# A change to a kernel

A Trainium2 kernel in raw Bass. Each change is traced through the code before it is run; then its result is given, and at the end why.

## The inputs

From the reference program:

~~~python
D_MODEL = 1024
BATCH = 1
SEQ = 256
DEPTH = 1
DEC_BATCH = 8
DEC_SEQ = 1
PAST_LEN = 2048
PAGE_SIZE = 128
HG_HEADS = 8
HG_KEY = 128
HG_VAL = D_MODEL // HG_HEADS
HG_KW = HG_HEADS * HG_KEY
HG_VW = HG_HEADS * HG_VAL
HG_CHUNK = 32
POOL_WINDOWS = (2, 4, 8, 16)
POOL_GROUPS = 4
POOL_W = D_MODEL
POOL_GW = POOL_W // POOL_GROUPS
POOL_BUF = 15
N_EXPERTS = 32
TOP_K = 4
D_FF = D_MODEL
SWIGLU_LIMIT = 7.0
SWIGLU_ALPHA = 1.702
MOE_BLOCK = 128
PLE_DIM = 256
EPS = 1e-6
IN_COLS = 2 * HG_KW + 2 * HG_VW + POOL_W + 2 * D_MODEL
kernel_name = "hgrn2_pool_gated_moe_ple_step"
_drawn_inputs = setup_inputs
def setup_inputs(seed: int = 0) -> dict:
    key = jax.random.key(seed)
    ks = iter(jax.random.split(key, 32))
    def nrm(shape, scale):
        return scale * jax.random.normal(next(ks), shape, jnp.float32)
    def gain(shape):
        return 1.0 + nrm(shape, 0.05)
    return {
        "x_prompt": nrm((BATCH, SEQ, D_MODEL), 1.0),
        "x_sample": nrm((DEC_BATCH, DEC_SEQ, D_MODEL), 1.0),
        "p_prompt": nrm((DEPTH, BATCH, SEQ, PLE_DIM), 1.0),
        "p_sample": nrm((DEPTH, DEC_BATCH, DEC_SEQ, PLE_DIM), 1.0),
        "state_hgrn": nrm((DEPTH, DEC_BATCH, HG_HEADS, HG_KEY, HG_VAL), 0.5),
        "state_pool": nrm((DEPTH, DEC_BATCH, POOL_BUF, POOL_W), 1.0),
        "g_mix": gain((DEPTH, D_MODEL)),
        "w_in": nrm((DEPTH, D_MODEL, IN_COLS), D_MODEL ** -0.5),
        "hg_lb_logits": nrm((DEPTH + 1, HG_KW), 0.1),
        "hg_norm": gain((DEPTH, HG_VAL)),
        "w_pool": nrm((DEPTH, POOL_GROUPS, POOL_GW, POOL_GW), POOL_GW ** -0.5),
        "pool_scale": gain((DEPTH, POOL_W)),
        "w_out": nrm((DEPTH, D_MODEL, D_MODEL), D_MODEL ** -0.5),
        "g_ffn": gain((DEPTH, D_MODEL)),
        "w_router": nrm((DEPTH, D_MODEL, N_EXPERTS), D_MODEL ** -0.5),
        "b_router": nrm((DEPTH, N_EXPERTS), 0.01),
        "w_gate": nrm((DEPTH, N_EXPERTS, D_MODEL, D_FF), D_MODEL ** -0.5),
        "b_gate": nrm((DEPTH, N_EXPERTS, D_FF), 0.01),
        "w_up": nrm((DEPTH, N_EXPERTS, D_MODEL, D_FF), D_MODEL ** -0.5),
        "b_up": nrm((DEPTH, N_EXPERTS, D_FF), 0.01),
        "w_down": nrm((DEPTH, N_EXPERTS, D_FF, D_MODEL), D_FF ** -0.5),
        "b_down": nrm((DEPTH, N_EXPERTS, D_MODEL), 0.01),
        "g_ple": gain((DEPTH, D_MODEL)),
        "w_ple_gate": nrm((DEPTH, D_MODEL, D_MODEL), D_MODEL ** -0.5),
        "w_ple_proj": nrm((DEPTH, PLE_DIM, D_MODEL), PLE_DIM ** -0.5),
        "g_final": gain((D_MODEL,)),
    }
def setup_inputs(seed=0):
    import zlib
    import numpy as np
    out = dict(_drawn_inputs(seed))
    spreads = {}
    factors = {'b_gate': 8.0, 'b_up': 8.0, 'b_down': 8.0, 'g_ple': 7.31}
    for name, (base, spread) in spreads.items():
        noise = np.random.default_rng([zlib.crc32(name.encode()), seed]).standard_normal(out[name].shape)
        drawn = base * np.exp(spread * noise) if base else spread * noise
        out[name] = __import__('jax').numpy.asarray(drawn.astype(out[name].dtype))
    for name, factor in factors.items():
        out[name] = (out[name] * factor).astype(out[name].dtype)
    return out
~~~

## The kernel

This version passes the check below. Parts that the changes do not touch are left out, as marked.

~~~python
from contextlib import ExitStack
import numpy as np
import concourse.bass as bass
from concourse import mybir
F32 = mybir.dt.float32
I32 = mybir.dt.int32
U32 = mybir.dt.uint32
ALU = mybir.AluOpType
ACT = mybir.ActivationFunctionType
AX_X = mybir.AxisListType.X
P = 128
D = 1024
SEQ = 256
NS = 8
# ... lines 15 to 47 left out
def bank_jobs():
# ... lines 49 to 83 left out
    jobs += [(("rank",), 4, "v"), (("wT",), 5, "a")]
# ... lines 85 to 93 left out
def build(nc, x_prompt, x_sample, p_prompt, p_sample, state_hgrn, state_pool, g_mix, w_in,
# ... lines 95 to 100 left out
    drain_count, before = {}, {}
    seen, last = {"a": 0, "v": 0}, {}
    for name, bank, e in jobs:
        seen[e] += 1
        drain_count[name] = seen[e]
        before[name] = last.get(bank)
        last[bank] = name
    with ExitStack() as ctx:
        def sem(name):
            return ctx.enter_context(nc.semaphore(name))
        arena = ctx.enter_context(nc.sbuf_tensor("arena", [P, 53208], F32))
        bank = [ctx.enter_context(nc.psum_tensor(f"bank{n}", [P, HALF], F32)) for n in range(8)]
# ... lines 113 to 132 left out
        before_t = view(take(P), P)
        ones = view(take(P), P)
# ... lines 135 to 239 left out
        s_dve = sem("vector_step")
        s_act = sem("scalar_step")
        s_const = sem("constants_ready")
        s_x = [sem(f"x_tile{t}_loaded") for t in range(NT)]
        s_w0 = [sem(f"quarter{n}_of_first_chunk_loaded") for n in range(4)]
        s_w = [sem(f"w_in_slot{n}_loaded") for n in range(NSLOT)]
        names = ("gmix pscale gffnr lbin hgn br wr wpool s0 wout bufrows bias bdown wproj gple gfin ptok").split()
        ld = {n: sem(f"{n}_loaded") for n in names}
        s_rows = sem("normalised_rows_ready")
        s_sumsq = sem("squares_summed")
        s_sqs = sem("squares_of_sample_rows_summed")
        s_osq = sem("sample_output_rms_ready")
        s_lb = sem("lower_bound_ready")
        s_lbe = sem("lower_bound_exponentials")
        s_sig = sem("sigmoid_in_sbuf")
        s_tfull = sem("tmp_filled")
        s_fdone = sem("forget_gate_ready")
        s_prep = sem("hgrn_vector_step")
        s_prepa = sem("hgrn_scalar_step")
        s_sczero = sem("score_buffer_zeroed")
        s_gsg = sem("output_gate_sigmoid")
        s_gaf = sem("merge_gate_applied")
        s_flat = sem("sample_output_normalised")
        s_qm = sem("sample_queries_ready")
        s_vrows = sem("sample_values_in_dram")
        s_spread = [sem(f"sample_values_spread_{n}") for n in range(3)]
        s_snew = sem("new_sample_state")
        s_decay = sem("sample_state_decayed")
        s_snst = sem("sample_state_stored")
        s_merged = sem("merged_slice_ready")
        s_rt = sem("router_vector_step")
        s_rta = sem("router_exponentials")
        s_oh = sem("token_selectors_ready")
        s_ohw = sem("weighted_selectors_ready")
        s_used = sem("granule_used")
        s_gr = [sem(f"granule{g}_loaded") for g in range(RING)]
        s_twin = [sem(f"two_places{g}_loaded") for g in range(RING // 2)]
        s_half = [sem(f"first_half_of_last_piece{n}_loaded") for n in range(2)]
        s_ple = [sem(f"embedding_gate_weights{g}_loaded") for g in range(4)]
        s_yh = sem("first_half_of_last_output_in_psum")
        s_yhs = sem("first_half_of_last_output_in_sbuf")
        s_xTk = sem("turned_slice_times_gain_ready")
        s_xTg = sem("turned_x_without_last_pair_times_gain")
        s_ust = sem("pooling_rows_stored")
        s_pooled = sem("pooled_rows_ready")
        s_gate = sem("gate_sums_ready")
        s_up = sem("up_sums_ready")
        s_uph = sem("first_half_of_last_up_sums_ready")
        s_gclip = sem("gate_clipped")
        s_gsig = sem("gate_sigmoid_ready")
        s_uclip = sem("up_clipped")
        s_actr = sem("activation_ready")
        s_xg = sem("gathered_rows_in_psum")
        s_xe = sem("expert_input_ready")
        s_cT = sem("combine_matrix_in_psum")
        s_c = sem("combine_matrix_ready")
        s_aT = sem("activation_transposed")
        s_aTs = sem("activation_transposed_in_sbuf")
        s_y = sem("expert_output_in_psum")
        s_ys = sem("expert_output_in_sbuf")
        s_mix = sem("combined_slice_in_psum")
        s_mixed = sem("combined_slice_added_to_turned_x")
        s_esel = sem("expert_selector_ready")
        s_xs = sem("sample_rows_in_four_row_groups")
# ... lines 304 to 309 stand in the diff
        s_end = sem("experts_done")
        s_stst = sem("prompt_state_stored")
        s_dloop = sem("vector_step_in_expert")
        s_sq3 = sem("squares_before_gate_summed")
        s_r3 = sem("rms_before_gate_ready")
        s_xfin = sem("x_final")
        s_sqf = sem("final_squares_summed")
        s_fin = sem("final_rms_ready")
        s_xog = sem("final_rows_times_gain")
        s_yout = sem("y_ready")
        s_yout_a = sem("first_half_of_last_tile_ready")
        s_kept = sem("old_pool_rows_stored")
        s_out = sem("outputs_stored")
        n_out = [0]
        def fill_done(ins, name):
            ins.then_inc(filled, 1)
        def wait_filled(eng, name):
            eng.wait_ge(filled, order[name] + 1)
        def wait_drained(eng, name):
            eng.wait_ge(drained[drainer[name]], drain_count[name])
        def drain_done(ins, name):
            ins.then_inc(drained[drainer[name]], 1)
        def job_bank(name):
            return bank[jobs[order[name]][1]]
        def lanes(t):
            return slice(0, TS[t])
        def toks(t):
            return slice(t * P, t * P + TS[t])
        def every_fourth(a):
            return a.rearrange("r (g p j) -> r g p j", g=2, j=4)
        def by_fours(a):
            return a.rearrange("r (g j p) -> r g p j", g=2, j=4)
        def half_by_fours(a):
            return a.rearrange("r (j p) -> r p j", j=4)
        def half_every_fourth(a):
            return a.rearrange("r (p j) -> r p j", j=4)
        def halves(h):
            return slice(h * HALF, (h + 1) * HALF)
        def pieces(t):
            return range(2 if t < 2 else 4)
        def cols(t, n):
            return halves(n) if t < 2 else slice(n * 256, (n + 1) * 256)
        def piece(name):
            _, t, n = name
            return job_bank(name)[:, :] if t < 2 else job_bank(name)[32 * n:32 * n + NS, 0:256]
        def gate_cols(t, n):
            return slice(256 + 256 * n, 512 + 256 * n) if t == 1 and n > 0 else cols(t, n)
        def gate_piece(r, t, n):
            return job_bank(("pg" + r, t, n))[:, 0:256] if t == 1 and n > 0 else piece(("pg" + r, t, n))
        last_use = [("q", 3), ("q", 7), ("f", 3), ("f", 7), ("v", "s", 3), ("v", 1, 1),
                    ("gT", 3), ("gT", 7), ("gaT", 3), ("gaT", 7)]
        rows_of = state_pool.rearrange("o b j d -> (o b j) d")
        o_jobs = [("o", t, half) for t in range(2) for half in range(2)]
        def turned_bank(name, dst, copy):
            _, t, half = name
            n = TS[t]
            ks_ = slice(4 * half, 4 * half + 4) if t < 2 else slice(0, KD)
            src = job_bank(name)[:, 0:(ks_.stop - ks_.start) * n].rearrange("p (k t) -> p k t", t=n)
            copy(name, dst[:, ks_, toks(t)], src)
        OPENING, STEADY = (2, 3, 6, 7), (0, 1, 6, 7)
        def nth(at_):
            return at_ - sum(n < at_ for n in early)
        def place_of(at_):
            return (nth(at_) + len(early)) % RING
# ... lines 374 to 377 left out
        def _(sp):
# ... lines 379 to 381 left out
            for c, (_, col) in enumerate(W_CHUNKS):
                if c >= NSLOT:
                    wait_filled(sp, last_use[c - NSLOT])
                for n in range(4 if c == 0 else 0):
                    ks_ = slice(2 * n, 2 * n + 2)
# ... lines 387 to 403 left out
            def load_twins(i, e, count):
                for at_ in range(count):
# ... lines 406 to 481 left out
        def _(pool):
# ... lines 483 to 490 left out
            step(pool.memset(ones, 1.0))
            step(pool.memset(eps, EPS))
            pool.memset(stat, 0.0).then_inc(s_const, 1)
            step(pool.memset(before_t, 1.0))
            step(pool.affine_select(out=before_t, in_=before_t, compare_op=ALU.is_gt, fill=0.0, base=0,
# ... lines 496 to 553 left out
            for r in range(4):
                rows = slice(r * NE, (r + 1) * NE)
# ... lines 556 to 560 left out
            for r in range(4):
                rows = slice(r * NE, (r + 1) * NE)
                step(pool.tensor_copy(esel[rows].rearrange("p (e c) -> p e c", e=2),
                                      ident[rows, r * NE:r * NE + 2].unsqueeze(2).to_broadcast([NE, 2, CAP])))
            for r in range(4):
                rows = slice(r * NE, (r + 1) * NE)
# ... lines 567 to 593 left out
        def _(pe):
# ... lines 595 to 597 left out
            def turn_half_rows(tag, src, t, half, n_used=0):
# ... lines 599 to 607 left out
                fill_done(ins, name)
# ... lines 609 to 626 left out
            def chunk_step(kind, n, k, signal=None):
                w = w_slot[chunk_no[(kind, n)] % NSLOT]
                for t in range(2):
# ... lines 630 to 634 left out
                    if k == KD - 1:
                        fill_done(ins, name)
# ... lines 637 to 642 left out
            def turned_blocks(tag, kind, blocks):
                for c in blocks:
# ... lines 645 to 650 left out
                    fill_done(ins, name)
            def sample_rows(kind, chunks):
# ... lines 653 to 658 left out
                for k in range(KD):
                    for j in range(4):
# ... lines 661 to 663 left out
                        if k == KD - 1:
                            fill_done(ins, (kind, "s", j))
# ... lines 666 to 672 left out
            fill_done(pe.transpose(bank[7][:, 0:33], lgin[0:33, :], ident[0:33, 0:33]), ("lb",))
# ... lines 674 to 681 left out
            for k in range(KD):
                pe.wait_ge(s_w0[k // 2], 16)
                for h in range(4):
                    ins = pe.matmul(job_bank(("q", h))[:, 0:T], w_slot[0][:, k, h * P:(h + 1) * P], hT[:, k, :],
                                    start=(k == 0), stop=(k == KD - 1))
                    if k == KD - 1:
                        fill_done(ins, ("q", h))
            for kind in ("q", "f"):
                for h in range(4 if kind == "q" else 0, H):
# ... lines 691 to 697 left out
                    fill_done(ins, (kind, h))
# ... lines 699 to 710 left out
            for h in range(H):
                ins = pe.matmul(bank[7][0:NS, 2 * P + h:2 * P + h + 1], qk_s[:, h, :], ones[:, 0:1],
                                start=True, stop=True)
            fill_done(ins, ("os",))
# ... lines 715 to 717 left out
            for t in range(2):
                for half in range(2):
# ... lines 720 to 725 left out
                    fill_done(ins, name)
            for t in range(2):
                for half in range(2):
# ... lines 729 to 732 left out
                    fill_done(ins, name)
# ... lines 734 to 737 left out
            def state_steps(t, half):
                for c in range(4):
                    begin(("dS", t, half, c))
                for j in range(4):
                    hh = slice((4 * half + j) * P, (4 * half + j + 1) * P)
                    for c in range(4):
                        rr = slice(CH * c, CH * c + CH)
                        ins = pe.matmul(job_bank(("dS", t, half, c))[:, j * P:(j + 1) * P], ktok[rr, t, hh],
                                        v[rr, t, hh], start=True, stop=True)
                        if j == 3:
                            fill_done(ins, ("dS", t, half, c))
# ... lines 749 to 753 left out
            for t in range(2):
                for half in range(2):
# ... lines 756 to 772 left out
                    fill_done(ins, name)
# ... lines 774 to 776 left out
            for half in range(2):
# ... lines 778 to 782 left out
                fill_done(ins, name)
# ... lines 784 to 793 left out
            fill_done(ins, ("bo",))
# ... lines 795 to 801 left out
            for c in range(KD):
# ... lines 803 to 809 left out
                fill_done(ins, name)
# ... lines 811 to 815 left out
            def product(tag, t, src, w, slices=KD):
                if t < 2:
                    for half in range(2):
# ... lines 819 to 822 left out
                                            start=(k == 0), stop=(k == slices - 1))
                            if t == 0 and half == 0 and k == 0:
                                ins.then_inc(s_used, 4)
                        fill_done(ins, name)
                else:
                    begin((tag, 2, 0))
                    for k in range(slices):
                        pe.wait_ge(s_merged, k + 1)
                        for n in pieces(t):
                            ins = pe.matmul(piece((tag, 2, n)), src[:, k, toks(2)],
                                            quarter(w, k, n), start=(k == 0), stop=(k == slices - 1))
                            if k == slices - 1:
                                fill_done(ins, (tag, 2, n))
            product("x1", 2, mT, wout)
            product("x1", 0, mT, wout)
            def merge_product(half, ks):
                name = ("x1", 1, half)
                for k in ks:
                    if k == 0:
                        begin(name)
                    ins = pe.matmul(job_bank(name)[:, :], mT[:, k, toks(1)], wout[:, k, halves(half)],
                                    start=(k == 0), stop=(k == KD - 1))
                    if k == KD - 1:
                        fill_done(ins, name)
            def turn_x(t, half, n_used=0):
                for n in pieces(t)[2 * half:2 * half + 2] if t == 2 else (half,):
                    wait_drained(pe, ("x1", t, n))
                name, n = ("xq", t, half), TS[t]
                begin(name)
                for j, k in enumerate(range(4 * half, 4 * half + 4) if t < 2 else range(KD)):
                    if t == 2 and k == 4:
                        wait_drained(pe, ("x1", 2, 3))
                    ins = pe.transpose(job_bank(name)[:, j * n:(j + 1) * n], x[0:n, t, k * P:(k + 1) * P],
                                       ident[0:n, 0:n])
                    if j == 0 and n_used:
                        ins.then_inc(s_used, n_used)
                fill_done(ins, name)
            def logits(out, t, ks):
                for k in ks:
                    for c in (0, 32, 64, 96)[:1 if t < 2 else 4]:
                        ins = pe.matmul(out[c:c + TS[t], t * NE:(t + 1) * NE], hT[:, k, toks(t)], wr[:, k, :],
                                        start=(k == 0), stop=(k == KD - 1), skip_group_check=True)
                return ins
            merge_product(0, range(4))
            turn_x(2, 0)
            turn_x(0, 0)
            turn_x(0, 1)
            merge_product(0, range(4, KD))
            pe.wait_ge(ld["wr"], 16)
            begin(("lg", 0))
            wait_drained(pe, ("xq", 2, 0))
            logits(bank[0], 2, range(KD))
            wait_drained(pe, ("xq", 0, 1))
            fill_done(logits(bank[0], 0, range(KD)), ("lg", 0))
            merge_product(1, range(KD))
            def rank(t, lhs, rows, s, start, stop):
                return pe.matmul(bank[4][rows, t * NE:(t + 1) * NE], lhs, msk[lanes(s), s, :], start=start, stop=stop,
                                 skip_group_check=True)
            def count(s, start, stop):
                return pe.matmul(bank[4][0:8, 3 * NE:4 * NE], ones[lanes(s), 0:8], msk[lanes(s), s, :], start=start,
                                 stop=stop, skip_group_check=True)
            turn_x(1, 0, 6)
            begin(("rank",))
            pe.wait_ge(s_rt, 1)
# ... lines 887 to 917 stand in the diff
                    rows = slice(32 * r, 32 * r + NS)
                    pe.matmul(bank[OPENING[r]][:, j * P:(j + 1) * P], x[rows, 2, j * P:(j + 1) * P], oh[rows, 2, :],
                              start=False, stop=False, skip_group_check=True, tile_position=(32 * r, 0))
            def turn_weights():
                pe.wait_ge(s_rt, 4)
                begin(("wT",))
                for t in range(NT):
                    for r in range(4):
                        ins = pe.matmul(bank[5][r * NE:(r + 1) * NE, toks(t)], wdn[lanes(t), t, :],
                                        ident[lanes(t), lanes(t)], start=True, stop=True, tile_position=(0, r * NE))
                fill_done(ins, ("wT",))
            def down_bias(k):
                rows = slice(k // 4 * NE, (k // 4 + 1) * NE)
                pe.matmul(bank[4 + k % 4][:, 0:T], bias_dd[rows, k % 4:HALF:4], wT[rows, :], start=True,
                          stop=False, skip_group_check=True, tile_position=(rows.start, 0))
            def turn_x1(k):
                for t in range(NT):
                    pe.matmul(bank[4 + k % 4][:, toks(t)], x[lanes(t), t, k * P:(k + 1) * P], ident[lanes(t), lanes(t)],
                              start=(t == 0), stop=False, skip_group_check=True)
            def turn_embeddings():
                pe.wait_ge(ld["ptok"], 32)
                for k in range(2):
                    begin(("pT", k))
                    for t in range(NT):
                        ins = pe.transpose(job_bank(("pT", k))[:, toks(t)], ptok[lanes(t), t, k * P:(k + 1) * P],
                                           ident[lanes(t), lanes(t)])
                    fill_done(ins, ("pT", k))
            def hp(one):
                return slice(CAP * one, CAP * one + CAP)
            def gather(ks, banks, signal=None, n_used=1):
                for k in ks:
                    for t in range(2):
                        ins = pe.matmul(bank[banks[k // 2]][:, (k % 2) * P:(k % 2 + 1) * P], x[:, t, k * P:(k + 1) * P], oh[:, t, :],
                                        start=(k % 2 == 0 and t == 0), stop=False, skip_group_check=True)
                        if signal and k == 0 and t == 0:
                            ins.then_inc(signal, n_used)
            def gather_samples(halves_, banks):
                for j in range(2):
                    for r in [r for half in halves_ for r in (2 * half, 2 * half + 1)]:
                        rows = slice(32 * r, 32 * r + NS)
                        ins = pe.matmul(bank[banks[r]][:, j * P:(j + 1) * P], x[rows, 2, j * P:(j + 1) * P], oh[rows, 2, :],
                                        start=False, stop=True, skip_group_check=True, tile_position=(32 * r, 0))
                        if j == 1 and r % 2 == 1:
                            ins.then_inc(s_xg, 1)
            def turn_half(out, src, c):
                for j in range(4):
                    k = 4 * c + j
                    ins = pe.transpose(out[c][:, j * P:(j + 1) * P], src[:, k * P:(k + 1) * P], ident)
                return ins
            def project(t, n):
                name = ("pp", t, n)
                begin(name)
                for k in range(2):
                    for j in ((n,) if t < 2 else range(4)):
                        ins = pe.matmul(piece(("pp", t, j)), pT[k][:, toks(t)], wproj[:, k, cols(t, j)],
                                        start=(k == 0), stop=(k == 1))
                        if k == 1:
                            fill_done(ins, ("pp", t, j))
            def pair(i0, n, opening=False, late=False, biased=False, last=False, project_tiles=False, alone=False, twins=False,
                     next_twins=False):
                i = i0 + n
                n_used = 2 if twins else 1
                def granules(m, g, n=n, twins=twins):
                    for one in range(2):
# ... lines 982 to 1025 left out
                                    k = 2 * g + j
                                    for one in range(2):
                                        ins = pe.matmul(out[c][hp(one), :],
                                                        src[:, k * P + CAP * one:k * P + CAP * one + CAP],
                                                        w[one][:, j, halves(c)], start=False, stop=(k == KD - 1))
                                        if c == 1 and j == 1 and one == 0:
                                            ins.then_inc(s_used, n_used)
                                if c == 0:
                                    ins.then_inc(s_uph, 1)
                            continue
                        halved = last and (m, g) == (2, 3)
                        if halved:
                            w = [gran[(2 * NGRAN * PER - 2 + one) % RING] for one in range(2)]
                            for one in range(2):
                                pe.wait_ge(s_half[one], 16)
                        else:
                            w = list(granules(m, g))
                        for j in range(2):
                            if halved and j == 1:
                                w = list(granules(m, g))
                            k = 2 * g + j
                            for c in range(2):
                                if halved and j == 1 and c == 1:
                                    ins.then_inc(s_yh, 1)
                                for one in range(2):
                                    ins = pe.matmul(out[c][hp(one), :],
                                                    src[:, k * P + CAP * one:k * P + CAP * one + CAP],
                                                    w[one][:, j, halves(c)], start=(first and k == 0),
                                                    stop=(k == KD - 1))
                                    if m == 1 and k == 0 and c == 0 and one == 0:
                                        ins.then_inc(s_used, n_used)
                                    if j == 1 and c == 1 and not (g == 3 and one == 1) and (g % 2 or not twins):
                                        ins.then_inc(s_used, n_used)
                    return ins
                def biases(n_esel):
                    pe.wait_ge(s_esel, n_esel)
                    for r in range(4):
                        rows = slice(r * NE, (r + 1) * NE)
                        pe.matmul((GATE + UP)[r][:, :], esel[rows], bias_gu[rows], start=(r >= 2), stop=False,
                                  skip_group_check=(r < 2), tile_position=(r * NE, 0))
                def turn_combination(out):
                    pe.wait_ge(s_ohw, i + 1)
                    for t in range(NT):
                        ins = pe.transpose(out[:, toks(t)], ohw[lanes(t), t, :], ident[lanes(t), lanes(t)])
                        if t == 0:
                            ins.then_inc(s_used, n_used)
                    ins.then_inc(s_cT, 1)
                def next_gate_steps():
                    for g in range(3):
                        if g != 1:
                            pe.wait_ge(s_xe, 2 * i + 3 + g // 2)
                        w = list(granules(0, g, n + 1, next_twins))
                        for j in range(2):
                            k = 2 * g + j
                            for c in range(2):
                                for one in range(2):
                                    ins = pe.matmul(GATE[c][hp(one), :],
                                                    xT_e[:, k * P + CAP * one:k * P + CAP * one + CAP],
                                                    w[one][:, j, halves(c)], start=(k == 0), stop=False)
                                    if j == 1 and c == 1 and (g % 2 or not next_twins):
                                        ins.then_inc(s_used, 2 if next_twins else 1)
                if opening:
                    for name in (("lg", 0), ("lg", 1), ("xq", 0, 0), ("x1", 1, 0), ("xq", 2, 0)):
                        wait_drained(pe, name)
# ... lines 1090 to 1095 stand in the diff
                    pe.wait_ge(s_mixed, 8 * (i + 1))
                    products(0, GATE, xT_e, True, range(3))
                    biases(i + 1)
                products(0, GATE, xT_e, False, range(3, 4)).then_inc(s_gate, 1)
                products(1, UP, xT_e, False).then_inc(s_up, 1)
                if not last:
                    if project_tiles:
                        wait_drained(pe, ("pp", 2, 3))
                    if late:
                        wait_drained(pe, ("pT", 1))
                    pe.wait_ge(s_oh, i + 2)
                    pe.wait_ge(s_gclip, i + 1)
                    pe.wait_ge(s_mixed, 8 * (i + 1))
                    gather(range(KD), STEADY, s_used, n_used)
                else:
                    turn_combination(bank[7])
                if project_tiles:
                    wait_drained(pe, ("pp", 1, 1))
                for c in range(2):
                    pe.wait_ge(s_actr, 2 * i + c + 1)
                    turn_half(AT, act_sb, c).then_inc(s_aT, 1)
                if not last:
                    gather_samples(range(2), STEADY)
                y = GATE if last else UP
                products(2, y, actT, True).then_inc(s_y, 1)
                if not last:
                    turn_combination(bank[4])
                def mix(ks, banks):
                    for k in ks:
                        out = bank[banks[k]][:, 0:T]
                        if late:
                            turn_x1(k)
                        if biased:
                            down_bias(k)
                        pe.matmul(out, y_sb[:, k * P:(k + 1) * P], comb, start=not (late or biased), stop=True,
                                  skip_group_check=True).then_inc(s_mix, 1)
                if last:
                    pe.wait_ge(s_c, i + 1)
                    pe.wait_ge(s_yhs, 1)
                    mix(range(4), (2, 3, 4, 5, 6, 7, 0, 1))
                    pe.wait_ge(s_ys, 2 * i + 2)
                    mix(range(4, KD), (2, 3, 4, 5, 6, 7, 0, 1))
                    finish("")
                else:
                    if alone:
                        pe.wait_ge(s_xe, 2 * i + 4)
                    else:
                        next_gate_steps()
                    pe.wait_ge(s_ys, 2 * i + 2)
                    pe.wait_ge(s_c, i + 1)
                    if opening:
                        for name in (("wT",), ("rank",)):
                            wait_drained(pe, name)
                    if biased:
                        pe.wait_ge(ld["bdown"], 64)
                    mix(range(4), (4, 5, 6, 7))
                    for k in range(4, KD):
                        pe.wait_ge(s_mixed, 8 * (i + 1) + k - 3)
                        mix((k,), (4, 5, 6, 7, 4, 5, 6, 7))
                    if not alone:
                        biases(i + 2)
            def finish(r):
                blocks = NBLK if r else 1
                def turn_back(t):
                    pe.wait_ge(s_mixed, 8 * (blocks * PAIRS + 1))
                    for half in range(2):
# ... lines 1162 to 1165 left out
                        fill_done(ins, name)
                def gate(t, half):
                    name = ("pg" + r, t, half)
                    begin(name)
                    for k in range(KD):
                        for n in ((half,) if t < 2 else range(4)):
                            ins = pe.matmul(gate_piece(r, t, n), xT[:, k, toks(t)], gran[k // 2][:, k % 2, gate_cols(t, n)],
                                            start=(k == 0), stop=(k == KD - 1))
                            if k == KD - 1:
                                fill_done(ins, ("pg" + r, t, n))
                def first_gate(ks):
                    for k in ks:
# ... lines 1178 to 1182 left out
                        for half in range(2):
# ... lines 1184 to 1189 left out
                            if k == KD - 1:
                                fill_done(ins, name)
# ... lines 1192 to 1231 left out
        def _(act):
# ... lines 1233 to 1248 left out
            def squares(scratch, count, tiles=range(NT)):
                for t in tiles:
                    if count == 0:
# ... lines 1252 to 1254 left out
                    s = stat[lanes(t), 4 * count + t:4 * count + t + 1]
# ... lines 1256 to 1349 left out
            for t in range(2):
                for half in range(2):
# ... lines 1352 to 1357 left out
                    for j in range(4):
                        hh = slice(j * P, (j + 1) * P)
# ... lines 1360 to 1429 left out
            def finish(r):
# ... lines 1431 to 1443 left out
                def sum_final(t, n, c):
                    w = gate_cols(t, n) if t < 2 else slice(0, D)
# ... lines 1446 to 1495 left out
        def _(dve):
# ... lines 1497 to 1525 left out
            for t, half in ((0, 1), (2, 0), (1, 1)):
                name, n = ("hT", t, half), TS[t]
                ks_ = slice(4 * half, 4 * half + 4) if t < 2 else slice(0, KD)
# ... lines 1529 to 1590 left out
            for j in range(4):
                for a in range(2):
                    hh = slice((2 * j + a) * P, (2 * j + a + 1) * P)
# ... lines 1594 to 1617 left out
            def head_norm(t, half):
# ... lines 1619 to 1622 left out
                for j in range(4):
                    hh = slice((4 * half + j) * P, (4 * half + j + 1) * P)
# ... lines 1625 to 1657 left out
            for g, w in enumerate(WINDOWS):
                two, src, shift = slice(2 * g, 2 * g + 2), uT[:, 2 * g:2 * g + 2], 1
# ... lines 1660 to 1673 left out
            for g, w in enumerate(WINDOWS):
                two = slice(2 * g, 2 * g + 2)
# ... lines 1676 to 1681 left out
            for t in range(2):
                for half in range(2):
                    name, four = ("oT", t, half), slice(4 * half, 4 * half + 4)
# ... lines 1685 to 1730 left out
                dve.tensor_tensor(by_expert(ohw), by_expert(oh), weight, ALU.mult).then_inc(s_ohw, 1)
            def select_experts(i):
                mine = eis[:, bass.ds(2 * i, 2)].unsqueeze(2).to_broadcast([P, 2, CAP])
                dve.tensor_copy(esel.rearrange("p (e c) -> p e c", e=2), mine).then_inc(s_esel, 1)
            def turned_x1(t, half):
                name, n = ("xq", t, half), TS[t]
                ks_ = slice(4 * half, 4 * half + 4) if t < 2 else slice(0, KD)
                k4 = ks_.stop - ks_.start
                wait_filled(dve, name)
                drain_done(dve.tensor_tensor(hT[:, ks_, toks(t)], job_bank(name)[:, 0:k4 * n].rearrange(
                    "p (k t) -> p k t", t=n), gffn_4[:, ks_].unsqueeze(2).to_broadcast([P, k4, n]), ALU.mult), name)
            experts = iota[:, 0:NE].unsqueeze(1).to_broadcast([P, TOPK, NE])
            def choose(tiles):
                for t in tiles:
                    ins = dve.max(top[:, t, :], lg[:, t, :])
                step(ins)
                for t in tiles:
                    ins = dve.max_index(topi[:, t, :], top[:, t, :], lg[:, t, :])
                step(ins)
                for t in tiles:
                    ins = dve.tensor_copy(topf[:, t, :], topi[:, t, :])
                step(ins)
                for t in tiles:
                    ins = dve.tensor_tensor(hit[:, t], experts, topf[:, t, 0:TOPK].unsqueeze(2).to_broadcast(
                        [P, TOPK, NE]), ALU.is_equal)
                step(ins)
                for t in tiles:
                    ins = dve.tensor_reduce(msk[:, t, :], hit[:, t].rearrange("p k e -> p e k"), AX_X, ALU.add)
                ins.then_inc(s_rt, 1)
            def logits(c, t):
                rows = slice(c, c + TS[t])
                return dve.scalar_tensor_tensor(lg[rows, t, :], job_bank(("lg", t % 2))[rows, t * NE:(t + 1) * NE],
                                                rinv[rows, t:t + 1], br_b[rows], ALU.mult, ALU.add)
            step(dve.memset(lg[:, 2, :], 0.0))
            turned_x1(2, 0)
            turned_x1(0, 0)
            turned_x1(0, 1)
            step(root(0))
            add_to_x("x1", 1, (0,))
            dve.wait_ge(ld["br"], 16)
            wait_filled(dve, ("lg", 0))
            for c in (0, 32, 64, 96):
                logits(c, 2)
            drain_done(logits(0, 0), ("lg", 0))
            wait_drained(dve, ("lg", 0))
            choose((2, 0))
            add_to_x("x1", 1, (1,))
            turned_x1(1, 0)
            def slots_of(b, tiles=slice(0, NT)):
                return dve.scalar_tensor_tensor(slot_tab[:, tiles, b * NE:(b + 1) * NE],
                                                bank[4][:, 0:NT * NE].rearrange("p (t e) -> p t e", t=NT)[:, tiles],
                                                FAR - CAP * b, msk[:, tiles], ALU.add, ALU.mult)
            turned_x1(1, 1)
            dve.wait_ge(s_rank2, 1)
            step(slots_of(0, slice(0, NT, 2)))
            select_first((0,), s_oh2)
            root(1).then_inc(s_rinv, 1)
            wait_filled(dve, ("lg", 1))
            dve.wait_ge(s_rinv, 1)
            drain_done(logits(0, 1), ("lg", 1))
            wait_drained(dve, ("lg", 1))
            choose((1,))
            select_first((2,), s_oh2)
            dve.tensor_tensor(exw, top[:, :, 0:TOPK], top[:, :, 0:1].to_broadcast([P, NT, TOPK]), ALU.subtract)\
               .then_inc(s_rt, 1)
# ... lines 1796 to 1802 stand in the diff
                dve.wait_ge(s_xg, c + 1)
                for n in range(2):
                    ks_ = slice(4 * c + 2 * n, 4 * c + 2 * n + 2)
                    ins = dve.tensor_tensor(xT_e[:, ks_.start * P:ks_.stop * P].rearrange("p (k c) -> p k c", k=2),
                                            bank[OPENING[2 * c + n]][:, 0:2 * P].rearrange("p (k c) -> p k c", k=2),
                                            gffn_4[:, ks_].unsqueeze(2).to_broadcast([P, 2, P]), ALU.mult)
                ins.then_inc(s_xe, 1)
            first_rows_in(0)
            first_rows_in(1)
            dve.wait_ge(s_rta, 1)
            step(dve.tensor_reduce(ssum, exw, AX_X, ALU.add))
            step(dve.reciprocal(rsum, ssum))
            step(dve.tensor_tensor(exw, exw, rsum.to_broadcast([P, NT, TOPK]), ALU.mult))
            step(dve.tensor_tensor(hit, hit, exw.unsqueeze(3).to_broadcast(one_hot), ALU.mult))
# ... lines 1817 to 1822 stand in the diff
            dve.wait_ge(s_rt, 4)
            step(dve.tensor_tensor(wt_tab[:, :, 0:NBLK * NE].rearrange("p t (b e) -> p t b e", e=NE),
                                   wdn.unsqueeze(2).to_broadcast([P, NT, NBLK, NE]),
                                   rms.unsqueeze(2).unsqueeze(3).to_broadcast([P, NT, NBLK, NE]), ALU.mult))
            def pair(i, first=False, last=False):
                dve.wait_ge(s_xg, 2 * i + 2)
                weigh_tokens(i)
                dve.wait_ge(s_ohw, i + 1)
                if not last:
                    select_tokens(i + 1)
                dve.wait_ge(s_gate, i + 1)
                for c in range(2):
                    ins = dve.tensor_scalar(g_sb[:, halves(c)], bank[c][:, :], LIMIT, None, ALU.min)
                ins.then_inc(s_gclip, 1)
                dve.wait_ge(s_gsig, i + 1)
                dve.tensor_tensor(g_sb, g_sb, sig_sb, ALU.mult).then_inc(s_dloop, 1)
                if first:
                    wait_drained(dve, ("wT",))
                    dve.memset(stat[:, 20:21], 0.0).then_inc(s_mixed, 8)
                    dve.wait_ge(s_esel, 1)
                def clip_up(c):
                    dve.tensor_scalar(u_sb[:, halves(c)], bank[2 + c][:, :], LIMIT, -LIMIT, ALU.min, ALU.max).then_inc(s_uclip, 1)
                def activate(c):
                    dve.wait_ge(s_uclip, 2 * i + c + 1)
                    dve.scalar_tensor_tensor(by_fours(act_sb)[:, c], every_fourth(u_sb)[:, c], 1.0, every_fourth(g_sb)[:, c],
                                             ALU.add, ALU.mult).then_inc(s_actr, 1)
                if last:
                    dve.wait_ge(s_dloop, i + 1)
                    dve.wait_ge(s_uph, 1)
                    clip_up(0)
                    activate(0)
                    dve.wait_ge(s_up, i + 1)
                    clip_up(1)
                    activate(1)
                else:
                    dve.wait_ge(s_up, i + 1)
                    clip_up(0)
                    clip_up(1)
                    dve.wait_ge(s_dloop, i + 1)
                    activate(0)
                    activate(1)
                if not last:
                    select_experts(i + 1)
                for c in range(2):
                    dve.wait_ge(s_aT, 2 * i + c + 1)
                    dve.tensor_copy(actT[:, halves(c)], bank[4 + c][:, :]).then_inc(s_aTs, 1)
                dve.wait_ge(s_y, i + 1)
                dve.tensor_copy(half_by_fours(y_sb[:, halves(1)]), half_every_fourth(bank[1 if last else 3][:, :])).then_inc(s_ys, 2 if last else 1)
                if last:
                    for k in range(KD):
                        src = bank[(2 + k) % 8][:, 0:T]
                        dve.wait_ge(s_mix, 8 * i + k + 1)
                        dve.wait_ge(s_xTg, k + 1)
                        dve.scalar_tensor_tensor(xT[:, k, :], src, gple[:, k:k + 1], xT[:, k, :], ALU.mult, ALU.add)\
                           .then_inc(s_xTk, 1)
                        dve.tensor_tensor(xt[:, k, :], src, xt[:, k, :], ALU.add).then_inc(s_mixed, 1)
                    finish("")
                else:
                    for k in range(KD):
                        src = bank[4 + k % 4][:, 0:T]
                        dve.wait_ge(s_mix, 8 * i + k + 1)
                        if first:
                            ins = dve.tensor_copy(xt[:, k, :], src)
                        else:
# ... lines 1887 to 1889 left out
            def finish(r):
# ... lines 1891 to 1916 left out
                final(2, slice(0, D), 3)
                scale(0, slice(0, D), 13)
                scale(2, slice(0, D), 14)
# ... lines 1920 to 1957 left out
~~~

## The check

Each version is built for the chip and then run in the instruction-level simulator with its race detector on. The run must end, and the outputs must be finite and agree with the reference within bounds. A version can fail by a data race, a semaphore race, a deadlock, NaN or inf, wrong values, a read of memory that it has not written, or a refusal by the build. The simulator fills memory that was never written with NaN and refuses most reads of bytes that still belong to an earlier tile.

## Change 1, to the kernel above

~~~diff
--- before.py
+++ after.py
@@ -304,6 +304,7 @@
         s_regrouped = sem("rows_of_x_regrouped_by_fours")
         s_sel = sem("tokens_of_experts_found")
         s_rank2 = sem("ranks_of_first_tile_and_samples_in_psum")
+        s_rank1 = sem("second_tile_ranked")
         s_oh2 = sem("first_selectors_of_first_tile_and_samples_ready")
         s_rinv = sem("rms_of_last_tile_ready")
         s_early = {n: sem(f"early_piece{n}_loaded") for n in early}
@@ -887,31 +888,29 @@
             rank(0, before_t, slice(0, P), 0, True, True)
             rank(2, ones, slice(0, P), 0, False, False)
             for c in (0, 32, 64, 96):
-                rank(2, before_t[0:NS, 0:NS], slice(c, c + NS), 2, False, True)
+                ins = rank(2, before_t[0:NS, 0:NS], slice(c, c + NS), 2, False, True)
+            ins.then_inc(s_rank2, 1)
             turn_x(1, 1)
-            rank(1, ones, slice(0, P), 0, False, False)
-            rank(1, ones[0:NS, :], slice(0, P), 2, False, False)
-            count(0, False, False)
-            count(2, False, False).then_inc(s_rank2, 1)
             begin(("lg", 1))
             wait_drained(pe, ("xq", 1, 0))
             logits(bank[1], 1, range(4))
             wait_drained(pe, ("xq", 1, 1))
             fill_done(logits(bank[1], 1, range(4, KD)), ("lg", 1))
+            pe.wait_ge(s_oh2, 1)
+            rank(1, ones, slice(0, P), 0, False, False)
+            rank(1, ones[0:NS, :], slice(0, P), 2, False, False)
             GATE, UP, AT = bank[0:2], bank[2:4], bank[4:6]
             def first_gather(t, ks):
                 for k in ks:
                     ins = pe.matmul(bank[OPENING[k // 2]][:, (k % 2) * P:(k % 2 + 1) * P], x[:, t, k * P:(k + 1) * P],
                                     oh[:, t, :], start=(k % 2 == 0 and t == 0), stop=(t == 1), skip_group_check=True)
                 return ins
-            pe.wait_ge(s_oh2, 1)
             pe.wait_ge(s_xs, 1)
             for name in (("xq", 0, 0), ("x1", 1, 0)):
                 wait_drained(pe, name)
             first_gather(0, range(KD))
             pe.wait_ge(s_rt, 2)
-            rank(1, before_t, slice(0, P), 1, False, True)
-            fill_done(count(1, False, True), ("rank",))
+            rank(1, before_t, slice(0, P), 1, False, True).then_inc(s_rank1, 1)
             pe.wait_ge(s_oh2, 2)
             for j in range(2):
                 for r in range(4):
@@ -1090,6 +1089,9 @@
                     pe.wait_ge(ld["bias"], 64)
                     pe.wait_ge(s_xe, 1)
                     products(0, GATE, xT_e, True, range(3))
+                    count(0, False, False)
+                    count(2, False, False)
+                    fill_done(count(1, False, True), ("rank",))
                     biases(i + 1)
                 elif alone:
                     pe.wait_ge(s_xe, 2 * i + 1)
@@ -1796,7 +1798,7 @@
             one_hot = [P, NT, TOPK, NE]
             dve.wait_ge(s_rt, 2)
             dve.memset(slot_tab[:, :, NBLK * NE:NTAB], 0.0)
-            wait_filled(dve, ("rank",))
+            dve.wait_ge(s_rank1, 1)
             step(slots_of(0, slice(1, 2)))
             select_first((1,), s_oh)
             def first_rows_in(c):
@@ -1817,6 +1819,7 @@
             dve.tensor_reduce(wdn, hit.rearrange("p t k e -> p t e k"), AX_X, ALU.add).then_inc(s_rt, 1)
             for b in range(1, NBLK):
                 slots_of(b)
+            wait_filled(dve, ("rank",))
             step(dve.tensor_reduce(stat[0:8, 16:17], bank[4][0:8, 3 * NE:4 * NE], AX_X, ALU.max))
             drain_done(dve.tensor_scalar(flag, stat[0:1, 16:17], CAP + 0.5, None, ALU.is_gt), ("rank",))
             dve.memset(wt_tab[:, :, NBLK * NE:NTAB], 0.0)
~~~

### Trace

1. Hunks in order.
- H1 adds semaphore `s_rank1`.
- H2 (PE): `s_rank2` moves from `count(2, ...)` to the last `rank(2, before_t...)`. The two partial `rank(1, ones...)` matmuls move behind `("lg", 1)` and behind `pe.wait_ge(s_oh2, 1)`, which moves up. `count(0)`, `count(2)` and `count(1)` leave. The last `rank(1, before_t...)` increments `s_rank1` and `fill_done(("rank",))` leaves. Touches bank[4], `filled`.
- H3 (PE, `pair`, opening branch): the three `count` matmuls and `fill_done(..., ("rank",))` land between `products(0, GATE, ...)` and `biases(i + 1)`. Touches bank[4][0:8, 96:128].
- H4 (DVE): `wait_filled(dve, ("rank",))` becomes `dve.wait_ge(s_rank1, 1)`.
- H5 (DVE): `wait_filled(dve, ("rank",))` now stands after the `slots_of(b)` loop, before the max over the counts.

2. Layout of bank[4], with NE = 32 and NT = 3: tile 0 in columns 0:32, tile 1 in 32:64, tile 2 in 64:96, counts in 96:128 on partitions 0:8. PE accesses to it after the change:
- W1: `rank(0)`, `rank(2, ...)` five times, the last incrementing `s_rank2`.
- W2: two `rank(1, ones...)`, after `s_oh2 >= 1`.
- W3: `rank(1, before_t...)`, after `s_rt >= 2`, incrementing `s_rank1`.
- W4: three `count`, in the opening pair.

DVE reads of it:
- R1: `slots_of(0, slice(0, NT, 2))`, after `s_rank2 >= 1`.
- R2: `slots_of(0, slice(1, 2))`, after `s_rank1 >= 1`.
- R3: `slots_of(b)` for b = 1..NBLK-1, all 128 partitions, columns 0:96.
- R4: the `tensor_reduce` over columns 96:128, after `wait_filled`.

3. The rule. The Trainium skill, "PSUM — Partial Sum Buffer", states that two engines touching the same bank and 32-partition quadrant at once collide even at disjoint columns, so guarding goes by bank and quadrant. It also states that matmuls start and complete in program order. Every W must therefore be ordered against every R, columns notwithstanding.

4. W1 against R1. `s_rank2` sits on the last matmul of W1, so all six have completed when R1 starts. Columns 0:32 and 64:96 are complete at that point. `turn_x(1, 1)` follows in its own job bank. Ordered.

5. W2 against R1. PE waits for `s_oh2 >= 1`, given by `select_first((0,), s_oh2)`, issued after `step(slots_of(0, slice(0, NT, 2)))`. The bodies of `step` and `select_first` are left out; if that increment sits on a DVE compute instruction issued after R1, R1 precedes that increment. This is the reason the wait moved up. Is there a cycle? `s_oh2 = 1` needs `turned_x1(1, 1)`, which waits for PE to fill `("xq", 1, 1)`, and `s_rank2`; PE gives that fill and `s_rank2` before the wait. None.

6. W3 against R1 and R2. W3 follows W2 on PE, hence follows R1. R2 waits for `s_rank1 >= 1`, attached to the W3 matmul itself, the last writer of columns 32:64. `s_rank1` has one increment and one wait in the printed lines, so the wait cannot be met by another increment.

7. Written bits. `rank(0, ..., True, True)` clears the bits of the whole bank on four quadrants. First writes with `start=False` to columns 64:96, 32:64 and 96:128 find clear bits and overwrite; later ones add. Does any `start=True` write reach bank[4] before W4? Between them PE writes OPENING = (2, 3, 6, 7), bank[1] for `("lg", 1)` and GATE = bank[0:2]. `turn_half(AT, ...)` into bank[4] comes later in the pair. So `count(0)` overwrites and `count(2)`, `count(1)` add: sums unchanged. `msk` is written only in `choose` in the printed lines, and `s_rt >= 2` was passed earlier.

8. Deadlock over `filled`? Job order is `("rank",)` then `("wT",)`, and `wait_filled` waits on `order[name] + 1` of one counter, so PE must fill rank before wT. `turn_weights` waits for `s_rt >= 4`; its call site is left out. `s_rt` counts: `choose((2, 0))` 1, `choose((1,))` 2, `exw` 3, `wdn` 4. All four increments precede the new `wait_filled(dve, ("rank",))` on DVE, so `turn_weights` cannot hang on it wherever it is called. W4 needs `ld["bias"]`, `s_xe >= 1` and whatever `products` waits for; `first_rows_in(0)` and `first_rows_in(1)` give `s_xe` 1 and 2 before the DVE wait. `biases` follows W4 and waits on `s_esel`. No cycle shows. Whether wT is filled before the opening pair, which would swap the two counts, rests on the unseen call and stays open.

9. W4 against R2. PE passes `pe.wait_ge(s_xe, 1)`; `first_rows_in(0)` increments it after `step(slots_of(0, slice(1, 2)))`. R2 is finished before `count(0)`.

10. W4 against R3. DVE order after the change: `first_rows_in(0)`, `first_rows_in(1)`, `dve.wait_ge(s_rta, 1)`, four steps, `wdn` with `s_rt` to 4, the `slots_of(b)` loop, then `wait_filled(dve, ("rank",))`.
- Does R3 wait for W4? Its last waits on PE are `s_xg` 1 and 2 and `s_rank1`, all incremented before W4. The wait that follows W4 stands after the loop. No.
- Does W4 wait for R3? Its printed waits are drains of lg, xq and x1 jobs, `ld["bias"]` and `s_xe >= 1`. Inside `products` (partly left out) at most `s_xe >= 2` can exist at this point, as DVE gives only two increments before R3. Even `s_rt >= 4` is incremented by the instruction before the loop. No DVE instruction between `wdn` and `wait_filled` carries an increment: `slots_of(b)` is issued bare. No.
- Before the change all counts preceded `fill_done(("rank",))` and DVE waited for it before R2, so R3 came after every PE write. That ordering left with H3 and H4.

11. Overlap in numbers. Trip b = 1 reads bank[4] partitions 0:128, columns 0:96, which includes quadrant 0; the last trip b = NBLK-1 reads the same. W4 writes bank[4] partitions 0:8, quadrant 0, columns 96:128. Bytes are disjoint, bank and quadrant are the same. NBLK is left out; `blocks = NBLK if r else 1` and the tables of `NBLK * NE` columns point to NBLK above 1, so the loop issues reads. A TensorE write and a VectorE read share bank 4, quadrant 0, with nothing ordering them.

12. Remaining places. R4 follows `wait_filled`, met by `count(1)` if fill order holds. `turn_half(AT, ...)` waits for `s_actr`, which DVE gives in `pair` after R3 and R4. The moved matmuls keep legal operands: SBUF inputs, fp32 PSUM output of 32 columns. One extra semaphore is small against the 256 on the core, of which some are reserved.

13. Weighing. No deadlock and no value change appear in the printed lines. The missing order of step 10 exists on every schedule, whatever the timing, and is a PSUM bank conflict between the moved `count` matmuls and the `slots_of(b)` loop. The fill-order question of step 8 is only possible and unseen. A pass would need an empty loop or a check that looks at bytes alone. The forecast is a data race on bank[4].

Verdict before the run: it fails with a data race (chance of passing: 30 in 100).

### Result

The version failed with a data race.

~~~text
PsumBankConflict: PSUM bank conflict (core 0): PE WRITE(bank4) and the earlier DVE READ(bank4) both use PSUM bank 4, partitions 0-31, and nothing orders them: the earlier instruction is DVE instruction #353 and engine PE is only synchronized with DVE instructions through #344.
Prior Instruction I-6603 : DVE TensorScalarPtr out=[dt.float32@arena_set+28304:[[53208, 128], [162, 3], [1, 32]]] in=[dt.float32@bank4_set:[[512, 128], [1, 96]], 3840, dt.float32@arena_set+50720:[[53208, 128], [1, 96]]] op0=AluOpType.add reverse0=False op1=AluOpType.mult reverse1=False apply_transpose=False is_tensor_scalar_addr=False is_scalar_tensor_tensor=True is_tensor_tensor_scan=False negate_second_output=False 
Current Instruction I-2288 :  PE Matmult out=[dt.float32@bank4_set+96:[[512, 8], [1, 32]]] in=[dt.float32@arena_set+50720:[[53208, 128], [1, 32]], dt.float32@arena_set+52032:[[53208, 128], [1, 8]]] start_tensor_calc=False stop_tensor_calc=False tile_size=(128, 32) tile_position=(0, 0) 
~~~

## Trying a fix

Step 10 found it: DVE #353 is a `slots_of(b)` read of `bank4`, I-2288 is `count(0)` writing at +96, and PE knows DVE only through #344. The counts must finish before the loop reads; waiting there needs no new semaphore and does not stall PE.

~~~diff
--- before.py
+++ after.py
@@ -1818,7 +1818,7 @@
             step(dve.tensor_tensor(hit, hit, exw.unsqueeze(3).to_broadcast(one_hot), ALU.mult))
             dve.tensor_reduce(wdn, hit.rearrange("p t k e -> p t e k"), AX_X, ALU.add).then_inc(s_rt, 1)
+            wait_filled(dve, ("rank",))
             for b in range(1, NBLK):
                 slots_of(b)
-            wait_filled(dve, ("rank",))
             step(dve.tensor_reduce(stat[0:8, 16:17], bank[4][0:8, 3 * NE:4 * NE], AX_X, ALU.max))
             drain_done(dve.tensor_scalar(flag, stat[0:1, 16:17], CAP + 0.5, None, ALU.is_gt), ("rank",))
~~~

`fill_done` sits on the last count, so the loop follows all three; `s_xe` keeps them after the second tile's slots. The wait crosses only bare `slots_of(b)`, so no increment is delayed. Four loop reads, likely from the 162-column table, would put `wdn` at #349; with PE synchronized only through #344, `turn_weights` had not passed `s_rt >= 4`, so `wT` cannot satisfy the wait early. Left-out bank 4 users remain the risk, which weighs little. Chance of passing: 88 in 100.

The patched version passed the check.

The pass confirms that waiting before the loop removes the conflict without a deadlock; the patched version was not run on a chip. The patch cures the fault. It gives up the overlap of `slots_of(b)` with the opening pair's first gate products. "no increment is delayed" is false as a general claim: `drain_done(..., ("rank",))` followed the wait and the loop in change 1 too, but now the loop cannot start until the counts are done, so that increment can come later. "does not stall PE" is not shown, because PE waits for that drain before the first `mix` of the opening pair. "The counts must finish before the loop reads" is stricter than the rule: a PE wait that put the loop before the counts would also order them. The count of four reads, `wdn` at #349 and the conclusion about `wT` are inferred, since `NBLK` and the layout of `slot_tab` are left out.

## Why change 1 failed

The deciding rule is from the Trainium skill, "PSUM — Partial Sum Buffer": two engines must be ordered per bank and 32-partition quadrant, even at disjoint columns.

Before the change, the last count filled `("rank",)`, and DVE waited for that before `slots_of(0, slice(1, 2))`, which protected the loop too.

On a chip an overlap in time would raise `PSUM_COLLISION` and can give the reader wrong data (not run).

The trace in hindsight. Step 10 decided it, with the bank and quadrant rule of step 3 and the overlap of step 11. Several steps rested on left-out lines: step 4 ("its own job bank") and step 7, whose list of PE writes omits `turn_x(1, 1)`; steps 5 and 9 on `step`, and step 5 also on `select_first`; step 10 on the waits in `products`, on where `s_xg` is incremented and on what ScalarE waits for before it gives `s_rta`; step 11 inferred NBLK above 1. The message settles that the loop issues reads and that the check goes by bank and quadrant. The fill-order doubt of step 8 showed no fault in the simulator: the patched version keeps the same PE code and passed.

To carry over. When matmuls move later on PE, list every VectorE or ScalarE access to the same PSUM bank and quadrant, not only to the same columns. Each such access must be ordered either before the moved matmuls or after them, directly or through other waits.
